# A change to a kernel

A Trainium2 kernel in raw Bass. Each change is traced through the code before it is run; then its result is given, and at the end why.

## The inputs

From the reference program:

~~~python
D_MODEL = 1024
BATCH = 1
SEQ = 512
DEPTH = 2
N_A_LAYERS = DEPTH // 2
N_B_LAYERS = DEPTH - N_A_LAYERS
HG_HEADS = 8
HG_DIM = D_MODEL // HG_HEADS
HG_CHUNK = 32
SW_Q_HEADS = 16
SW_KV_HEADS = 4
SW_HEAD_DIM = D_MODEL // SW_Q_HEADS
SW_GROUP = SW_Q_HEADS // SW_KV_HEADS
SW_WINDOW = 128
REL_BUCKETS = 32
REL_MAX_DIST = 128
FFN_DIM = 2816
CONV_WIDTH = 3
ALPHA = (2.0 * DEPTH) ** 0.25
BETA = (8.0 * DEPTH) ** -0.25
LN_EPS = 1e-5
RMS_EPS = 1e-6
DEPTH_2 = 1
HEAD_DIM = 64
MIX_WIDTH = D_MODEL
POOL_WIDTH = MIX_WIDTH // 4
POOL_GROUPS = 4
POOL_GROUP_DIM = POOL_WIDTH // POOL_GROUPS
POOL_WINDOWS = (2, 4, 8, 16)
FOX_WIDTH = MIX_WIDTH // 2
FOX_HEADS = FOX_WIDTH // HEAD_DIM
MEM_HEADS = 4
MEM_WIDTH = MEM_HEADS * HEAD_DIM
N_MEM = 256
Q_BLOCK = 128
EPS = 1e-6
SPLIT_SIZES = (POOL_WIDTH, POOL_WIDTH, FOX_WIDTH, FOX_WIDTH, FOX_WIDTH, FOX_HEADS, FOX_WIDTH, MEM_WIDTH, MEM_WIDTH)
IN_WIDTH = sum(SPLIT_SIZES)
_drawn_inputs = setup_inputs
def setup_inputs(seed=0):
    out = dict(first_inputs(seed))
    for name, value in second_inputs(seed + 1).items():
        if name != "x":
            out[name + "_2"] = value
    return out
def setup_inputs(seed=0):
    import zlib
    import numpy as np
    out = dict(_drawn_inputs(seed))
    spreads = {}
    factors = {'hgrn_lb_logits': 4.292,
     'hgrn_gnorm_w': 8.0,
     'swa_sinks': 8.0,
     'rel_bias': 4.137,
     'ffn_conv_b': 8.0,
     'norm_g_2': 6.59,
     'pool_scale_2': 8.0,
     'fox_q_g_2': 8.0,
     'fox_k_g_2': 8.0,
     'mem_norm_g_2': 8.0,
     'mem_q_g_2': 8.0,
     'mem_k_g_2': 8.0}
    for name, (base, spread) in spreads.items():
        noise = np.random.default_rng([zlib.crc32(name.encode()), seed]).standard_normal(out[name].shape)
        drawn = base * np.exp(spread * noise) if base else spread * noise
        out[name] = __import__('jax').numpy.asarray(drawn.astype(out[name].dtype))
    for name, factor in factors.items():
        out[name] = (out[name] * factor).astype(out[name].dtype)
    return out
~~~

## The kernel

This version passes the check below. Parts that the changes do not touch are left out, as marked.

~~~python
from contextlib import ExitStack
import numpy as np
import concourse.bass as bass
from concourse import mybir
F32 = mybir.dt.float32
F32R = mybir.dt.float32r
U32 = mybir.dt.uint32
ALU = mybir.AluOpType
ACT = mybir.ActivationFunctionType
AX_X = mybir.AxisListType.X
P = 128
D = 1024
KB = D // P
T = 512
TT = T // P
FFN = 2816
FB = FFN // P
DEPTH = 2
HEADS = 8
LEVELS = 7
BLK = 32
SWH = 16
MEM = 256
ALPHA = (2.0 * DEPTH) ** 0.25
LN_EPS = 1e-5
RMS_EPS = 1e-6
NEG = -1e30
TINY = 2.0 ** -64
SCALE = 64 ** -0.5
BUCKETS = 32
POOL_WINDOWS = (2, 4, 8, 16)
N_HG = 0
N_HO = N_HG + 16
N_F0 = N_HO + 4
N_D0 = N_F0 + FB
N_KV = N_D0 + FB // 2
N_SO = N_KV + 6
N_F1 = N_SO + 4
N_D1 = N_F1 + FB
N_MEM = N_D1 + FB // 2
N_V = N_MEM + 2
N_QM = N_V + 2
N_FG = N_QM + 1
N_QK0 = N_FG + 1
N_GM = N_QK0 + 1
N_OUT = N_GM + 8
N_ALL = N_OUT + 4
PARAMS = [("lb", 16), ("gnorm", 1), ("conv_w", 264), ("conv_b", 88), ("mix_g", 16), ("mix_b", 16),
          ("ffn_g", 16), ("ffn_b", 16), ("norm_g", 8), ("mem_g", 8), ("pool_scale", 2),
          ("fox_qg", 1), ("fox_kg", 1), ("mem_qg", 1), ("mem_kg", 1), ("forget_b", 1)]
CONSTS = [("ident", P), ("mean", P), ("mean64", P), ("causal", P), ("carry", T), ("eps_ln", 1),
          ("eps_rms", 1), ("one", 1)]
def columns(table):
    at, out = 0, {}
    for name, n in table:
        out[name] = (at, at + n)
        at += n
    return out, at
PCOL, NPAR = columns(PARAMS)
CCOL, NCON = columns(CONSTS)
def build(nc, stream, x_t, mem_t, params, consts, masks, sinks, rel_in, w_pool, out):
    bias_rows = nc.dram_tensor("bias_rows", (P, SWH, 2 * P), F32).ap()
    forget_rows = nc.dram_tensor("forget_rows", (8, T), F32).ap()
    bias_toeplitz = bass.AP(bias_rows.tensor, 0, [[SWH * 2 * P - 1, P], [2 * P, SWH], [1, 2 * P]])
    forget_bcast = [bass.AP(forget_rows.tensor, 2 * T * j, [[0, P], [T, 2], [1, T]]) for j in range(4)]
    sinks_bcast = bass.AP(sinks.tensor, 0, [[0, P], [1, SWH]])
    with ExitStack() as ctx:
        def sb(name, shape, dt=F32, scope=ctx):
# ... lines 69 to 74 stand in the diff
        H = sb("H", [P, KB, T])
        AH = sb("AH", [P, KB, T], F32R)
        AL = sb("AL", [P, KB, T], F32R)
        RAW = [sb(f"RAW{s}", [P, 2048]) for s in range(2)]
        WH = [sb(f"WH{s}", [P, 2048], F32R) for s in range(2)]
        WL = [sb(f"WL{s}", [P, 2048], F32R) for s in range(2)]
        PAR = sb("PAR", [P, NPAR])
        CON = sb("CON", [P, NCON])
        with ExitStack() as s:
            SQH, RH = sb("SQH", [P, T], F32, s), sb("RH", [P, T], F32, s)
# ... lines 85 to 94 stand in the diff
            MTB = sb("MTB", [P, 4, MEM], F32, s)
        INV = sb("INV", [P, 2, T])
        SINK3 = SINK[:, :].rearrange("p (o x b) -> p o x b", o=2, x=2)
        par = {k: PAR[:, a:b] for k, (a, b) in PCOL.items()}
        con = {k: CON[:, a:b] for k, (a, b) in CCOL.items()}
# ... lines 100 to 105 stand in the diff
            sb("OH_TAIL", [P, 2, T], F32, s)
            sb("OL_HEAD", [P, 4, T], F32, s)
            PS = sb("PS", [P, 2, T], F32, s)
        with ExitStack() as s:
            REL = sb("REL", [BUCKETS, SWH + 2 * P], F32, s)
            ROWS = sb("ROWS", [SWH, 2 * P], F32, s)
            ROWM = sb("ROWM", [SWH, 2 * P], F32, s)
        with ExitStack() as s:
            OH = sb("OH", [P, KB, T], F32R, s)
            OL = sb("OL", [P, KB, T], F32R, s)
            with ExitStack() as s1:
                E1, E2, KK0, BB0, EB, QQ0, QI, KD = (
                    sb(n, [P, 2, T], F32, s1) for n in ("E1", "E2", "KK0", "BB0", "EB", "QQ0", "QI", "KD"))
                DD = sb("DD", [P, 2, 2, T], F32, s1)
                QT = sb("QT", [P, 2, 2, T], F32, s1)
                KT_ = sb("KT_", [P, 2, 2, T], F32, s1)
                SS = sb("SS", [P, 2, TT, P], F32, s1)
                VV0 = sb("VV0", [P, TT, 2 * P], F32, s1)
                KK, BB, QQ, VV = (KK0, KK1), (BB0, BB1), (QQ0, QQ1), (VV0, VV1)
            with ExitStack() as s1:
                BIAS = sb("BIAS", [P, SWH, 2 * P], F32, s1)
                KT = sb("KT", [P, 2, T], F32, s1)
                VT = sb("VT", [P, TT, 2 * P], F32, s1)
                QB = sb("QB", [P, 8, T], F32, s1)
                PL = sb("PL", [P, 3, 4, 2 * P + 8], F32, s1)
                PT = sb("PT", [P, 2, 8, P], F32, s1)
            with ExitStack() as s1:
                sb("MS_GAP", [P, 40 * 256], F32, s1)
                MS = sb("MS", [P, KB, MEM], F32, s1)
            with ExitStack() as s1:
                WH3 = sb("WH3", [P, 2048], F32R, s1)
# ... lines 137 to 143 stand in the diff
                WL2 = sb("WL2", [P, 2048], F32R, s1)
            with ExitStack() as s1:
                FBC = sb("FBC", [P, 2, 2, T], F32, s1)
                QMN = sb("QMN", [P, 2, T], F32, s1)
                KM = sb("KM", [P, 2, MEM], F32, s1)
                VM = sb("VM", [P, 2, MEM], F32, s1)
                QKN = sb("QKN", [P, 2, 2, T], F32, s1)
                VF = sb("VF", [P, TT, T], F32, s1)
                SG = sb("SG", [P, 6, T], F32, s1)
                PL2 = sb("PL2", [P, 3, 2, T], F32, s1)
                PT2 = sb("PT2", [P, 2, 2, T], F32, s1)
                FG_ = SG[0:8, 2:6]
            with ExitStack() as s1:
                sb("FBC_GAP", [P, 2, 2, T], F32, s1)
                PD = sb("PD", [P, 2, T], F32, s1)
# ... lines 159 to 176 stand in the diff
        with ExitStack() as s:
            GH = sb("GH", [P, FB, T], F32R, s)
            GL = sb("GL", [P, FB, T], F32R, s)
            with ExitStack() as s1:
                CA = sb("CA", [P, 2, T], F32, s1)
# ... lines 182 to 187 stand in the diff
            sb("MT_GAP", [P, 44 * 256], F32, s)
            MT = sb("MT", [P, KB, MEM], F32, s)
        with ExitStack() as s:
            sb("BEHIND2", [P, 48 * 256], F32, s)
            SQ2 = sb("SQ2", [P, 2, 4, 2, T // 2], F32, s)
            SS2 = sb("SS2", [P, 2, 2, T // 2], F32, s)
            SY3 = sb("SY3", [P, 2, 2, T // 2], F32, s)
        bank = [ctx.enter_context(nc.psum_tensor(f"pair{i}", [P, 2, T], F32)) for i in range(4)]
        def bk(i):
            return bank[i // 2][:, i % 2]
        PIECES = ((0,), (1,), (2, 3), (4, 5), (6, 7))
        w_loaded = [sem("w_loaded0"), sem("w_loaded1")]
        e_loaded = [sem("e_loaded0"), sem("e_loaded1")]
        e_hi, e_lo = sem("e_hi"), sem("e_lo")
        w_hi, w_lo, hg_lo, w_used = sem("w_hi"), sem("w_lo"), sem("hg_lo"), sem("w_used")
        consts_in, rel_loaded, mem_loaded = sem("consts_in"), sem("rel_loaded"), sem("mem_loaded")
        x_loaded = [sem(f"x_loaded{q}") for q in range(len(PIECES))]
        first_loaded = [sem(f"first_loaded{q}") for q in range(len(PIECES) - 1)] + [w_loaded[0]]
        first_hi, first_lo, x_high, par_in = sem("first_hi"), sem("first_lo"), sem("x_high"), sem("par_in")
        x_back, inv_loaded = sem("x_back"), sem("inv_loaded")
        a_ready, ah_ready, o_ready, g_ready = sem("a_ready"), sem("ah_ready"), sem("o_ready"), sem("g_ready")
        m_ready, mh_ready = sem("m_ready"), sem("mh_ready")
        rel_mm, rows_made, rows_stored, bias_loaded = (sem(n) for n in ("rel_mm", "rows_made", "rows_stored", "bias_loaded"))
        lb_shifted, lb_exp = sem("lb_shifted"), sem("lb_exp")
        f_sig, fg_made, lf_made, b_made, q_made, gate_made = (
            sem(n) for n in ("f_sig", "fg_made", "lf_made", "b_made", "q_made", "gate_made"))
        eb_exp, kd_shifted, kd_exp, kd_made = (sem(n) for n in ("eb_exp", "kd_shifted", "kd_exp", "kd_made"))
        level_shifted, level_exp, level_made, level_mm, level_picked = (
            sem(n) for n in ("level_shifted", "level_exp", "level_made", "level_mm", "level_picked"))
        v_copied = sem("v_copied")
        kd_turned, kd_copied, kv_mm, state_made, o_mm, o_squared, o_summed, o_rstd, o_free = (
            sem(n) for n in ("kd_turned", "kd_copied", "kv_mm", "state_made", "o_mm", "o_squared", "o_summed", "o_rstd", "o_free"))
        r_done, y_ready, y_squared, y_summed, var_made, rstd_made, normed = (
            sem(n) for n in ("r_done", "y_ready", "y_squared", "y_summed", "var_made", "rstd_made", "normed"))
        y_added, y2_added = sem("y_added"), sem("y2_added")
        h_squared, h_summed, h_rstd, t_made = (sem(n) for n in ("h_squared", "h_summed", "h_rstd", "t_made"))
        m_squared, m_added, m_summed, m_rstd, tm_made = (sem(n) for n in ("m_squared", "m_added", "m_summed", "m_rstd", "tm_made"))
        u_read, a_silu = sem("u_read"), sem("a_silu")
        k_copied, v_copied_sw, qb_copied = sem("k_copied"), sem("v_copied_sw"), sem("qb_copied")
        s_mm, l_ready, p_exp, p_ready, p_turned, pt_ready, pv_mm = (
            sem(n) for n in ("s_mm", "l_ready", "p_exp", "p_ready", "p_turned", "pt_ready", "pv_mm"))
        n_squared, n_summed, n_rstd, n_made = (sem(n) for n in ("n_squared", "n_summed", "n_rstd", "n_made"))
        fox_v_mm, fox_v, vm_copied, half_mm, o_taken = (sem(n) for n in ("fox_v_mm", "fox_v", "vm_copied", "half_mm", "o_taken"))
        sg_made, pool_w_loaded, sink_put = sem("sg_made"), sem("pool_w_loaded"), sem("sink_put")
        z_taken, z_abs, z_exp, f_made, f_stored = (sem(n) for n in ("z_taken", "z_abs", "z_exp", "f_made", "f_stored"))
        f_bcast = [sem("f_bcast0"), sem("f_bcast1")]
        pooled, pool_mm = sem("pooled"), sem("pool_mm")
        out_ready, stored = sem("out_ready"), sem("stored")
        def wcols(slot):
            return (WH[slot][:, :].rearrange("p (k c) -> p k c", k=8), WL[slot][:, :].rearrange("p (k c) -> p k c", k=8))
        def wrows(slot):
            return (WH[slot][:, :].rearrange("p (k c) -> p k c", k=2), WL[slot][:, :].rearrange("p (k c) -> p k c", k=2))
        def halves(ap, m):
            return ap.rearrange("p h (n w m) -> p (h n) w m", w=2, m=m)
        SW_UNITS = [("sw", b, (2 * h, 2 * h + 1)) for b in range(8) for h in range(2)]
        SQ_CHUNK = (N_KV + 1, N_KV + 3, N_KV + 4, N_KV + 5)
        SV_CHUNK = N_KV + 2
        SO_BANK = (6, 7, 0, 1, 2, 3, 4, 5)
        LAST_UNITS = [("mem", b, (2 * h, 2 * h + 1)) for b in range(2) for h in range(2)] + \
                     [("fox", j, (n,)) for j in range(4) for n in range(TT)]
        V_BANK = (4, 5, 6, 7)
        QK_CHUNK = (N_QK0, N_GM + 1, N_GM + 3, N_GM + 5)
        E_CHUNK = (N_GM + 2, N_GM + 4, N_GM + 6, N_GM + 7)
        OUT_PAIR = (3, 1, 0, 2)
        OUT_BANK = (6, 7, 0, 1, 2, 3, 5, 4)
        DOWN_BANK = (4, 5, 6, 7, 0, 1, 2, 3)
        U_LAST = len(SW_UNITS)
        def keys_in(unit):
            return 2 * P if unit[0] == "mem" else (unit[2][0] + 1) * P
        def gate_of(unit):
            return unit[1] if unit[0] == "mem" else (2, 3, 0, 1)[unit[1]]
        def mixed_row(unit):
            return 6 + unit[1] if unit[0] == "mem" else 2 + unit[1]
        def ends_pair(i):
            return i >= 0 and (i + 1 == len(LAST_UNITS) or LAST_UNITS[i + 1][0:2] != LAST_UNITS[i][0:2])
        HG_F = [N_HG] + [N_HG + 4 + 4 * it for it in range(3)]
        HG_Q = [n + 1 for n in HG_F]
        HG_V = [n + 2 for n in HG_F]
        HG_G = [N_HG + 3 + 4 * it for it in range(4)]
        BY_DVE = range(1, N_HO + 2)
# ... lines 268 to 393 left out
        def _(pe):
# ... lines 395 to 406 left out
            def col_chunk(n, slot, banks, xh, xl, ms=(0, 1), ready=None, w=T, last=True, mid=None, ks=range(KB), skip=None):
                wh, wl = wcols(slot)
                for k in ks:
# ... lines 410 to 417 left out
                    for m in ms:
                        mm = three(banks[m][:, 0:w], wh[:, k, m * P:m * P + P], wl[:, k, m * P:m * P + P],
                                   xh[:, k], xl[:, k], k == 0, k == KB - 1)
                if last and ks[-1] == KB - 1:
                    mm.then_inc(w_used, 1)
            def tok_chunk(n, slot, outs, c0, c1, xh, xl, last=True, mid=None, ts=None):
                ts = ts or range(len(outs))
                wh, wl = wcols(slot)
                for t in ts:
                    if mid and t == 2:
                        mid()
                    for k in range(KB):
                        if t == 0 and k % 2 == 0:
                            lo_ready(n, k // 2)
                        mm = three(outs[t], xh[:, k, t * P:t * P + P], xl[:, k, t * P:t * P + P],
                                   wh[:, k, c0:c1], wl[:, k, c0:c1], k == 0, k == KB - 1)
# ... lines 434 to 505 left out
            def next_chunks(idx):
# ... lines 507 to 509 left out
                def part(n, half, places):
                    wh, wl = wcols(slot(n))
                    ts = cols_of(half)
                    for i in places:
# ... lines 514 to 520 left out
                        for m in range(2):
                            mm = three(banks[n][m][:, ts], wh[:, k, m * P:m * P + P], wl[:, k, m * P:m * P + P],
                                       AH[:, k, ts], AL[:, k, ts], i == 0, i == KB - 1)
                    if half == 1 and i == KB - 1:
# ... lines 525 to 529 left out
                if idx == 1:
                    pe.wait_ge(m_added, 1)
                    pe.matmul(bk(6)[:, 0:MEM], con["mean"], MS[:, 0], start=True, stop=True).then_inc(m_summed, 1)
# ... lines 533 to 680 left out
            pe.matmul(bk(7)[0:SWH, 0:2 * P], REL[:, 0:SWH], REL[:, SWH:SWH + 2 * P], start=True, stop=True).then_inc(rel_mm, 1)
# ... lines 682 to 723 left out
            def sw_half(c, piece, m):
# ... lines 725 to 728 left out
                for k in (2 * piece, 2 * piece + 1):
                    if m == 0 and k % 2 == 0:
                        lo_ready(n, k // 2)
                    mm = three(bk(6 + m), wh[:, k, m * P:m * P + P], wl[:, k, m * P:m * P + P], AH[:, k], AL[:, k], k == 0, k == KB - 1)
# ... lines 733 to 847 left out
            def half(n, m):
                wh, wl = wcols(slot(n))
                for k in range(KB):
                    if m == 0 and k % 2 == 0:
                        lo_ready(n, k // 2)
                    mm = three(bk(6 + m), wh[:, k, m * P:m * P + P], wl[:, k, m * P:m * P + P], AH[:, k], AL[:, k], k == 0, k == KB - 1)
# ... lines 854 to 930 left out
            col_chunk(N_MEM, slot(N_MEM), (bk(0), bk(1)), MH, ML, w=MEM)
            half_sums(3)
            rms_sums(0)
            tok_chunk(N_MEM + 1, slot(N_MEM + 1), [bk(2)[:, 256 * t:256 * t + 256] for t in range(2)], 0, 256, MH, ML)
# ... lines 935 to 1011 left out
        def _(act):
# ... lines 1013 to 1029 left out
            act.dma_start(ROWM[:, :], rel_in[BUCKETS:BUCKETS + SWH, SWH:]).then_inc(consts_in, 16)
            act.dma_start(REL[:, 0:SWH], rel_in[0:BUCKETS, 0:SWH]).then_inc(rel_loaded, 16)
            act.dma_start(REL[:, SWH:], rel_in[0:BUCKETS, SWH:]).then_inc(rel_loaded, 16)
# ... lines 1033 to 1043 left out
            act.activation(LB[:, 2:4], LB[:, 2:4], ACT.Exp).then_inc(lb_exp, 1)
            act.dma_start(CON[:, :], consts[:, 0:NCON]).then_inc(consts_in, 16)
            act.dma_start(MASK[:, :, :], masks).then_inc(consts_in, 16)
            act.dma_start(SINK[:, :], sinks_bcast).then_inc(consts_in, 16)
# ... lines 1048 to 1122 left out
            act.dma_start(bias_rows.rearrange("t h j -> h t j"),
                          ROWS[:, :].unsqueeze(1).broadcast_to([SWH, P, 2 * P])).then_inc(rows_stored, 16)
# ... lines 1125 to 1141 left out
            def layer_norm(idx, g, b, load=None):
# ... lines 1143 to 1173 left out
                def high(half, p):
                    ts, ms = cols_of(half), slice(2 * p, 2 * p + 2)
                    act.wait_ge(t_made, 4 * half + p + 1)
                    act.activation(AH[:, ms, ts], TN[:, ms, ts], ACT.Copy).then_inc(ah_ready, 1)
                for i in range(4):
                    square(0, i)
                if idx == 3:
# ... lines 1181 to 1193 left out
                    act.activation(SQH[:, :].rearrange("p (t c) -> p t c", t=2), bank[0][:, :, 0:MEM], ACT.Square).then_inc(n_squared, 1)
# ... lines 1195 to 1223 left out
                if idx == 1:
                    act.wait_ge(m_summed, 1)
                    rstd(MR[:, :], bk(6)[:, 0:MEM], 1.0, con["eps_rms"]).then_inc(m_rstd, 1)
# ... lines 1227 to 1230 left out
            def ffn(n_in, n_down, layer):
# ... lines 1232 to 1245 left out
                if layer == 1:
                    act.wait_ge(tm_made, KB)
                    for half in range(2):
                        act.activation(MH[:, 4 * half:4 * half + 4], MT[:, 4 * half:4 * half + 4], ACT.Copy).then_inc(mh_ready, 1)
# ... lines 1250 to 1414 left out
            for m in range(KB):
                act.wait_ge(out_ready, m + 1)
                act.dma_start(out[:, m], H[:, m]).then_inc(stored, 16)
            act.wait_ge(stored, 16 * KB)
        @block.vector
        def _(dve):
# ... lines 1421 to 1438 left out
            dve.tensor_tensor(LB[:, 0], lb[:, 0], lb[:, 1], ALU.max)
            dve.drain()
            for i in range(2):
                ins = dve.tensor_tensor(LB[:, 2 + i], lb[:, i], LB[:, 0], ALU.subtract)
# ... lines 1443 to 1449 left out
            dve.tensor_tensor(LB[:, 1], LB[:, 2], LB[:, 3], ALU.add)
            dve.drain()
            dve.reciprocal(LB[:, 1], LB[:, 1])
            dve.drain()
            dve.tensor_tensor(LB[:, 0], LB[:, 2], LB[:, 1], ALU.mult)
            dve.drain()
            dve.tensor_scalar(LB[:, 1], LB[:, 0], -1.0, 1.0, ALU.mult, ALU.add)
            dve.wait_ge(consts_in, 64)
            dve.wait_ge(rel_mm, 1)
            dve.tensor_tensor(ROWS[:, :], bk(7)[0:SWH, 0:2 * P], ROWM[:, :], ALU.add).then_inc(rows_made, 1)
            dve.drain()
            def forget(it):
                dve.wait_ge(f_sig, it + 1)
                for h in range(2):
                    col = slice(2 * it + h, 2 * it + h + 1)
                    dve.tensor_scalar(E1[:, h], E1[:, h], LB[:, 1, col], LB[:, 0, col], ALU.mult, ALU.add)
# ... lines 1466 to 1491 left out
            def pick(it, lv):
# ... lines 1493 to 1495 left out
                dve.memset(PAD[:, :], 0.0)
# ... lines 1497 to 1614 left out
            def layer_norm(idx):
# ... lines 1616 to 1672 left out
                def gained(half, p):
# ... lines 1674 to 1676 left out
                    for m in (2 * p, 2 * p + 1):
                        ins = dve.scalar_tensor_tensor(TN[:, m, ts], H[:, m, ts], par["norm_g"][:, m:m + 1], VAR[:, ts], ALU.mult, ALU.mult)
                    ins.then_inc(t_made, 1)
                def last_low(half, p):
                    ts, ms = cols_of(half), slice(2 * p, 2 * p + 2)
                    dve.wait_ge(ah_ready, 30 + 4 * half + p + 1)
                    dve.tensor_tensor(AL[:, ms, ts], TN[:, ms, ts], AH[:, ms, ts].bitcast(F32), ALU.subtract).then_inc(a_ready, 1)
# ... lines 1684 to 1858 left out
            for m in range(KB):
                dve.scalar_tensor_tensor(MT[:, m], (MTA if m < 4 else MTB)[:, m % 4], par["mem_g"][:, m:m + 1], MR[:, :],
                                         ALU.mult, ALU.mult).then_inc(tm_made, 1)
            for half in range(2):
                ms = slice(4 * half, 4 * half + 4)
                dve.wait_ge(mh_ready, half + 1)
                dve.tensor_tensor(ML[:, ms], MT[:, ms], MH[:, ms].bitcast(F32), ALU.subtract).then_inc(m_ready, 1)
# ... lines 1866 to 1868 left out
            for x in range(2):
                ins = dve.scalar_tensor_tensor(KM[:, x], bank[0][:, x, 0:MEM], par["mem_kg"], RH[:, x * MEM:x * MEM + MEM], ALU.mult, ALU.mult)
# ... lines 1871 to 1990 left out
            for m in range(KB):
# ... lines 1992 to 2041 left out
def kernel(**inputs):
# ... lines 2043 to 2093 left out
    rel_in = np.zeros((BUCKETS + SWH, SWH + 2 * P), np.float32)
    rel_in[0:BUCKETS, 0:SWH] = a["rel_bias"]
    rel_in[0:BUCKETS, SWH:] = hot
    rel_in[BUCKETS:, SWH:] = row_mask
# ... lines 2098 to 2101 left out
    arrays = {
        "stream": stream,
        "x_t": a["x"][0].reshape(T, KB, P).transpose(2, 1, 0),
        "mem_t": a["mem_2"][0].reshape(MEM, KB, P).transpose(2, 1, 0),
        "params": params, "consts": con, "masks": masks, "sinks": a["swa_sinks"].reshape(SWH),
# ... lines 2107 to 2111 left out
    out = nc.dram_tensor("out", (P, KB, T), F32, kind="ExternalOutput").ap()
# ... lines 2113 to 2116 left out
~~~

## The check

Each version is built for the chip and then run in the instruction-level simulator with its race detector on. The run must end, and the outputs must be finite and agree with the reference within bounds. A version can fail by a data race, a semaphore race, a deadlock, NaN or inf, wrong values, a read of memory that it has not written, or a refusal by the build. The simulator fills memory that was never written with NaN and refuses most reads of bytes that still belong to an earlier tile. The race detector takes semaphore waits and drains, with what follows from them, as order. Queue order serves between TensorE's matmuls and transposes, except in the row-tile case below; on another engine it does not order a compute instruction's write after an earlier compute instruction's read, whatever the distance. It also counts as data races, when nothing orders them, two engines on one PSUM bank and 32-partition quadrant, reads included; two matmuls from different row tiles of one tiling mode into one bank and quadrant; and two Pool instructions in which different Q7 cores both read or both write the same 16 partitions, the cores being counted from each operand's start partition. A wait on an engine's compute instruction covers its earlier compute instructions. Most reads of SBUF or PSUM bytes last written under another tensor's name are refused, padding included.

## Change 1, to the kernel above

~~~diff
--- before.py
+++ after.py
@@ -69,6 +69,10 @@
             return scope.enter_context(nc.sbuf_tensor(name, shape, dt))
         def sem(name):
             return ctx.enter_context(nc.semaphore(name))
+        SINK = sb("SINK", [P, SWH])
+        LB = sb("LB", [P, 4, 8])
+        SMALL = sb("SMALL", [P, 3, 3, 4])
+        PAD = sb("PAD", [P, 1])
         with ExitStack() as s:
             KK1, BB1, QQ1 = (sb(n, [P, 2, T], F32, s) for n in ("KK1", "BB1", "QQ1"))
             VV1 = sb("VV1", [P, TT, 2 * P], F32, s)
@@ -85,10 +89,6 @@
         with ExitStack() as s:
             MTA = sb("MTA", [P, 4, MEM], F32, s)
         MASK, SB = sb("MASK", [P, LEVELS - 1, P]), sb("SB", [P, 2, P])
-        SINK = sb("SINK", [P, SWH])
-        LB = sb("LB", [P, 4, 8])
-        SMALL = sb("SMALL", [P, 3, 3, 4])
-        PAD = sb("PAD", [P, 1])
         with ExitStack() as s:
             ST = sb("ST", [P, 2, 3 * P], F32, s)
         with ExitStack() as s:
@@ -100,6 +100,19 @@
         CONVW = par["conv_w"].rearrange("p (l t a j) -> p l t a j", l=2, t=3, a=2)
         CONVB = par["conv_b"].rearrange("p (l a j) -> p l a j", l=2, a=2)
         NMAX, SUMS, RDEN = (SMALL[:, i] for i in range(3))
+        with ExitStack() as s:
+            MH, ML = (sb(n, [P, KB, MEM], F32R, s) for n in ("MH", "ML"))
+            with ExitStack() as s1:
+                TN = sb("TN", [P, KB, T], F32, s1)
+        with ExitStack() as s:
+            WH4 = sb("WH4", [P, 2048], F32R, s)
+            with ExitStack() as s1:
+                RAW4 = sb("RAW4", [P, 2048], F32, s1)
+            WL4, WH5 = sb("WL4", [P, 2048], F32R, s), sb("WH5", [P, 2048], F32R, s)
+            with ExitStack() as s1:
+                RAW5 = sb("RAW5", [P, 2048], F32, s1)
+            WL5 = sb("WL5", [P, 2048], F32R, s)
+        sb("ROWS_SHIFT", [P, 48])
         with ExitStack() as s:
             sb("OH_HEAD", [P, 4, T], F32, s)
             PU = sb("PU", [P, 2, T], F32, s)
@@ -137,7 +150,7 @@
                 with ExitStack() as s2:
                     RAW3 = sb("RAW3", [P, 2048], F32, s2)
                 WL3 = sb("WL3", [P, 2048], F32R, s1)
-                sb("NEXT_GAP", [P, 24 * 256], F32, s1)
+                sb("NEXT_GAP", [P, 24 * 256 + 80], F32, s1)
                 WH2 = sb("WH2", [P, 2048], F32R, s1)
                 with ExitStack() as s2:
                     RAW2 = sb("RAW2", [P, 2048], F32, s2)
@@ -159,18 +172,6 @@
                 TP = sb("TP", [P, T], F32, s1)
                 WP = sb("WP", [P, 2, P], F32, s1)
             TO = con["carry"]
-        with ExitStack() as s:
-            MH, ML = (sb(n, [P, KB, MEM], F32R, s) for n in ("MH", "ML"))
-            with ExitStack() as s1:
-                TN = sb("TN", [P, KB, T], F32, s1)
-        with ExitStack() as s:
-            WH4 = sb("WH4", [P, 2048], F32R, s)
-            with ExitStack() as s1:
-                RAW4 = sb("RAW4", [P, 2048], F32, s1)
-            WL4, WH5 = sb("WL4", [P, 2048], F32R, s), sb("WH5", [P, 2048], F32R, s)
-            with ExitStack() as s1:
-                RAW5 = sb("RAW5", [P, 2048], F32, s1)
-            WL5 = sb("WL5", [P, 2048], F32R, s)
         RAW += [RAW2, RAW3, RAW4, RAW5]
         WH += [WH2, WH3, WH4, WH5]
         WL += [WL2, WL3, WL4, WL5]
@@ -182,6 +183,7 @@
                 CB = sb("CB", [P, 2, T], F32, s1)
                 MR = sb("MR", [P, MEM], F32, s1)
             with ExitStack() as s1:
+                sb("MEAN_GAP", [P, 80], F32, s1)
                 MEAN = sb("MEAN", [P, T], F32, s1)
                 VAR = sb("VAR", [P, T], F32, s1)
         with ExitStack() as s:
~~~

### Trace

1. Hunks in order.
   - SINK, LB, SMALL and PAD are allocated before the KK1 scope.
   - They are removed from after SB.
   - The MH/ML/TN and WH4/RAW4/WL4/WH5/RAW5/WL5 scopes move ahead of OH_HEAD, and a lasting `ROWS_SHIFT` [P, 48] follows them.
   - `NEXT_GAP` grows by 80 words.
   - The old MH..WL5 scopes are removed.
   - `MEAN_GAP` [P, 80] precedes MEAN.

   No instruction, semaphore or PSUM bank changes.

2. First two hunks. SINK takes 64 B, LB 128, SMALL 144 and PAD 4, so 340 B (384 if padded to 32). H and KK1 start together after them, so KK1, BB1, QQ1 and VV1 (16384 B) still cover H exactly. SQH/RH, MTA and MASK/SB (3072+1024) each fill the same 4096 B. The four small tensors formerly stood before ST, MTB and INV, so those keep their addresses. The permanent four share bytes with nothing.

3. Space, with 32 B padding. H to WL1 take 98304 B, PAR 456 words = 1824, CON 1027 words = 4108 (4128 padded), MASK+SB 4096, small tensors 384, INV 4096. Call the sum X = 112832. With ROWS_SHIFT the later base is X+192. The longest scope is GH 45056 + GL 45056 + CA 4096 + CB 4096 + MR 1024 = 99328 B, ending at 212352. Usable space is about 208 KiB, as the Trainium skill's SBUF page gives it. The HGRN scope ends at X+192+98304 = 211328. Both fit.

4. MH, ML, TN and slots 4 and 5 stay at X; OH, OL and GH move up 192 B.
   - MH is X..X+8192 and GH[3] is X+6336..X+8384, so GH[3]'s tail now meets ML and WL4.
   - TN starts at X+16384; GH[7] or OH[7] ends at X+16576, giving a 192 B overlap.
   - RAW5 starts at X+24576 and OL[3] ends at X+24768.

   Can a slot load reach rows still being read? For `GH`, each overlap only reaches a row of lower index than before. `w_used` is signalled on TensorE matmuls (in `col_chunk` at `if last and ks[-1] == KB - 1`), which covers all earlier TensorE reads. The load waits are left out, so this closes only for a load keyed to that signal.

5. Last stage. Does OH destroy an operand? OH[7] takes TN[0]'s first 192 B. TN is read for AH by ACT and in `last_low` by DVE. Mixed row 7 comes from mem unit 1, whose q chunk needs AH and AL, so `a_ready` of those reads stands before it. OL ends at X+32960, exactly where FBC starts: no overlap.

6. WH2 and RAW2, relative to X+192: WH2 is 74048..82240, RAW2/WL2 82240..90432. PL slots end at 77952, 82176 and 86400; PT slot 0 ends at 90496. RAW2 leaves PL[1], still meets PL[2] and PT[0], and does not reach PT[1]. WH2 newly touches PL[2], which RAW2 already covered. WH2's split follows RAW2's load, so an ordering good for RAW2 serves it.

7. RAW2 in the HGRN stage. KT_ ends at 90112 and SS begins there, so RAW2 newly takes SS's first 320 B. If the load waited only for KT_'s last reader, an output matmul could still read SS. The load's waits are left out; this stays open.

8. MEAN now starts at 90432, exactly at WL2's end, so the pair that may be live together stays apart. MEAN/VAR reach 94528: they enter VV0's first 320 B, and VV0 served iterations 0 and 2 while VV1 served 3. They also enter CB's first 320 B; CB's last product feeds GH/GL, whose matmuls on the first half of the columns precede the next norm's sums.

9. CA starts at 90112 and WL2 ends at 90432, so CA[:, 0, 0:80] now shares bytes with WL2. Does unit 0 of an FFN write CA while PE still reads slot 2 in `next_chunks`? At an FFN's start the answer depends on which chunk sits in slot 2 and on the first wait before CA; both are left out.

10. MS is 73728..81920 on that base. It loses 320 B of overlap with WH2 and gains none with RAW2. MR, at 98304..99328, meets no other scope. SQ2, SS2 and SY3 end at 73728, below WH2. No new read of another name's bytes is likely to appear.

11. Weighing. Sizes fit and the gaps match the live pairs: WL2 against MEAN, RAW2 against PL and PT. The riskiest new sharing is CA with WL2, then SS with RAW2; either would be a data race, but no printed line shows one. The line favouring a pass is `sb("MEAN_GAP", [P, 80], F32, s1)`, which keeps MEAN off WL2. The forecast is a pass, with a race as the main alternative.

Verdict before the run: it passes the check (chance of passing: 62 in 100).

### Result

The version passed the check. It also gave the right result on a Trainium2 chip.

## Why change 1 passed

A near version failed with a data race:

~~~text
RaceCondition: Single-core race (core 0)
WRITE(WH5) without proper synchronization with prior op WRITE(ML) which is DVE instruction #1000, but this WRITE is only synchronized with DVE instructions through #998.
Prior Instruction I-10217 : DVE TensorTensor wait:S[mh_ready]>=2 out=[dt.float32r@ML_set+1024:[[2048, 128], [1, 1024]]] in=[dt.float32@MT_set+1024:[[2048, 128], [1, 1024]], dt.float32@MH_set+1024:[[2048, 128], [1, 1024]]] op=AluOpType.subtract  update:S[m_ready]++1
[cut]
~~~

From that version to this one:

~~~diff
--- before.py
+++ after.py
@@ -102,4 +102,8 @@
         NMAX, SUMS, RDEN = (SMALL[:, i] for i in range(3))
         with ExitStack() as s:
+            MH, ML = (sb(n, [P, KB, MEM], F32R, s) for n in ("MH", "ML"))
+            with ExitStack() as s1:
+                TN = sb("TN", [P, KB, T], F32, s1)
+        with ExitStack() as s:
             WH4 = sb("WH4", [P, 2048], F32R, s)
             with ExitStack() as s1:
@@ -169,8 +173,4 @@
                 WP = sb("WP", [P, 2, P], F32, s1)
             TO = con["carry"]
-        with ExitStack() as s:
-            MH, ML = (sb(n, [P, KB, MEM], F32R, s) for n in ("MH", "ML"))
-            with ExitStack() as s1:
-                TN = sb("TN", [P, KB, T], F32, s1)
         RAW += [RAW2, RAW3, RAW4, RAW5]
         WH += [WH2, WH3, WH4, WH5]
~~~

The easiest break was the boundary between `ML` and `WH5`. `MH` and `ML` take 8192 B each per partition, so from a base X `ML` is X+8192 to X+16384. In the second scope `WH4` and `WL4` (with `RAW4`) take 16384 B, so `WH5` starts at X+16384. They only abut, and only because both scopes start at the same base.

The line that keeps this is `MH, ML = (sb(n, [P, KB, MEM], F32R, s) for n in ("MH", "ML"))`, placed before the slot scope and before `sb("ROWS_SHIFT", [P, 48])`.

In the near version the `MH`/`ML`/`TN` scope stayed at its old place, behind the lasting 192 B of `ROWS_SHIFT`, while `WH4` to `WL5` had moved ahead. `ML` then ended at X+16576 and its last 192 B lay under `WH5`. The message names that pair: the `WH5` write against DVE #1000, which writes `ML_set+1024`, the upper half holding those bytes. The `WH5` write was ordered only through #998.

The rule comes from the message: overlapping writes on two engines need a wait that covers the earlier one. Before the change both scopes also shared a base, which protected the pair there.

The trace in hindsight. Step 4 came nearest: it set "MH, ML, TN and slots 4 and 5 stay at X", the fact that decides the case, and compared them with `GH`, `OH` and `OL`. It never set `ML`'s end, X+16384, against `WH5`'s start, so the pair that raced nearby was not closed by name, and step 11 ranked other sharings as riskiest. The recounted sums hold: X = 112832, the longest scope ends at 212352 against about 208 KiB, `OH[7]` meets `TN` in 192 B. Steps 4, 5, 7, 8 and 9 rest partly on left-out waits. The simulator pass settles the doubts of steps 4, 7 and 9 for this version in the checker; the chip run shows a right result, not the ordering of each pair.

To carry over. When a change moves manually overlaid scopes across a new permanent allocation, compute the start and end of every pair that used to abut, including pairs moved together, since 192 B of shift on one of them can turn abutting into an unordered overlap.
